# Mixer phase: V projection, gMLP and output-projection head re-interleaved with the stick-breaking attention units, with new step counts, weight order and PSUM pools

A Trainium2 kernel in Tile, reviewed for correctness before it was run.

## The reference

~~~python
import math
import jax, jax.numpy as jnp
from jax import lax
import numpy as np
D_MODEL = 1024
BATCH = 1
SEQ = 512
DEPTH = 2
D_MIX = D_MODEL
D_A = D_MIX // 2
D_B = D_MIX - D_A
G_A = 8
DG_A = D_A // G_A
H_B = 8
DH_B = D_B // H_B
CHUNK = 128
Q_BLOCK = 128
PROJ_COLS = 2 * D_A + 3 * D_B
PEER_HEADS = 8
PEER_DK = 128
PEER_HALF = PEER_DK // 2
N_KEYS = 128
N_EXPERTS = N_KEYS * N_KEYS
PEER_TOPK = 16
PEER_TOK_BLOCK = 128
EPS = 1e-6
kernel_name = "hybrid_gmlp_stickbreak_peer_adaln"
def rms_norm(x, g):
    xf = x.astype(jnp.float32)
    y = xf * lax.rsqrt(jnp.mean(xf * xf, axis=-1, keepdims=True) + EPS)
    return (y * g.astype(jnp.float32)).astype(x.dtype)
def group_rms_norm(x, g, n_groups):
    shp = x.shape
    xg = x.reshape(shp[:-1] + (n_groups, shp[-1] // n_groups))
    xf = xg.astype(jnp.float32)
    y = xf * lax.rsqrt(jnp.mean(xf * xf, axis=-1, keepdims=True) + EPS)
    y = y.reshape(shp) * g.astype(jnp.float32)
    return y.astype(x.dtype)
def chunked_gmlp(u, v, w_s, b_s):
    B, T, _ = v.shape
    nc = T // CHUNK
    vg = v.reshape(B, nc, CHUNK, G_A, DG_A).astype(jnp.float32)
    mu = jnp.mean(vg, axis=-1, keepdims=True)
    var = jnp.mean(jnp.square(vg - mu), axis=-1, keepdims=True)
    vn = ((vg - mu) * lax.rsqrt(var + EPS)).astype(v.dtype)
    w_causal = jnp.tril(w_s)
    s = jnp.einsum("gts,bnsgd->bntgd", w_causal, vn)
    s = s + jnp.transpose(b_s)[None, None, :, :, None]
    return u * s.reshape(B, T, D_A)
def stick_breaking_attention(q, k, v):
    B, H, T, d = q.shape
    scale = 1.0 / math.sqrt(d)
    outs = []
    for i in range(T // Q_BLOCK):
        t0 = i * Q_BLOCK
        kend = t0 + Q_BLOCK
        qb = q[:, :, t0:kend]
        kb = k[:, :, :kend]
        vb = v[:, :, :kend]
        z = jnp.einsum("bhtd,bhsd->bhts", qb, kb).astype(jnp.float32) * scale
        t_idx = t0 + jnp.arange(Q_BLOCK)[:, None]
        s_idx = jnp.arange(kend)[None, :]
        mask = s_idx < t_idx
        log1m = jnp.where(mask, jax.nn.log_sigmoid(-z), 0.0)
        tail = lax.cumsum(log1m, axis=3, reverse=True) - log1m
        a = jnp.where(mask, jnp.exp(jax.nn.log_sigmoid(z) + tail), 0.0)
        outs.append(jnp.einsum("bhts,bhsd->bhtd", a.astype(v.dtype), vb))
    return jnp.concatenate(outs, axis=2)
def peer_layer(h, w_q, k1, k2, u_tab, v_tab):
    B, T, D = h.shape
    q = jnp.einsum("btd,dk->btk", h, w_q).reshape(B, T, PEER_HEADS, PEER_DK)
    q1, q2 = q[..., :PEER_HALF], q[..., PEER_HALF:]
    s1 = jnp.einsum("bthd,nd->bthn", q1, k1)
    s2 = jnp.einsum("bthd,nd->bthn", q2, k2)
    v1, i1 = lax.top_k(s1, PEER_TOPK)
    v2, i2 = lax.top_k(s2, PEER_TOPK)
    cand = (v1[..., :, None] + v2[..., None, :]).reshape(B, T, PEER_HEADS, PEER_TOPK * PEER_TOPK)
    cidx = (i1[..., :, None] * N_KEYS + i2[..., None, :]).reshape(B, T, PEER_HEADS, PEER_TOPK * PEER_TOPK)
    sc, pos = lax.top_k(cand, PEER_TOPK)
    eidx = jnp.take_along_axis(cidx, pos, axis=-1)
    g = jax.nn.softmax(sc.astype(jnp.float32), axis=-1).astype(h.dtype)
    n_blk = (B * T) // PEER_TOK_BLOCK
    HK = PEER_HEADS * PEER_TOPK
    h_blk = h.reshape(n_blk, PEER_TOK_BLOCK, D)
    idx_blk = eidx.reshape(n_blk, PEER_TOK_BLOCK, HK)
    g_blk = g.reshape(n_blk, PEER_TOK_BLOCK, HK)
    def eval_block(args):
        hb, ib, gb = args
        ue = jnp.take(u_tab, ib, axis=0)
        act = jax.nn.gelu(jnp.einsum("tkd,td->tk", ue, hb))
        ve = jnp.take(v_tab, ib, axis=0)
        return jnp.einsum("tk,tkd->td", gb * act, ve)
    y = lax.map(eval_block, (h_blk, idx_blk, g_blk))
    return y.reshape(B, T, D)
def setup_inputs(seed: int = 0) -> dict:
    key = jax.random.key(seed)
    ks = jax.random.split(key, 20)
    f = jnp.float32
    L = DEPTH
    x = jax.random.normal(ks[0], (BATCH, SEQ, D_MODEL), f)
    c = jax.random.normal(ks[1], (BATCH, D_MODEL), f)
    ada_w = jax.random.normal(ks[2], (L, D_MODEL, 6 * D_MODEL), f) * (0.5 * D_MODEL ** -0.5)
    ada_b = jax.random.normal(ks[3], (L, 6 * D_MODEL), f) * 0.02
    norm1_g = 1.0 + 0.02 * jax.random.normal(ks[4], (L, D_MODEL), f)
    norm2_g = 1.0 + 0.02 * jax.random.normal(ks[5], (L, D_MODEL), f)
    w_in = jax.random.normal(ks[6], (L, D_MODEL, PROJ_COLS), f) * D_MODEL ** -0.5
    sgu_w = jax.random.normal(ks[7], (L, G_A, CHUNK, CHUNK), f) * CHUNK ** -0.5
    sgu_b = 1.0 + 0.02 * jax.random.normal(ks[8], (L, G_A, CHUNK), f)
    out_norm_a = 1.0 + 0.02 * jax.random.normal(ks[9], (L, D_A), f)
    out_norm_b = 1.0 + 0.02 * jax.random.normal(ks[10], (L, D_B), f)
    w_out = jax.random.normal(ks[11], (L, D_MIX, D_MODEL), f) * D_MIX ** -0.5
    peer_wq = jax.random.normal(ks[12], (L, D_MODEL, PEER_HEADS * PEER_DK), f) * D_MODEL ** -0.5
    peer_k1 = jax.random.normal(ks[13], (L, N_KEYS, PEER_HALF), f) * PEER_HALF ** -0.5
    peer_k2 = jax.random.normal(ks[14], (L, N_KEYS, PEER_HALF), f) * PEER_HALF ** -0.5
    peer_u = jax.random.normal(ks[15], (L, N_EXPERTS, D_MODEL), f) * D_MODEL ** -0.5
    peer_v = jax.random.normal(ks[16], (L, N_EXPERTS, D_MODEL), f) * PEER_HEADS ** -0.5
    final_g = 1.0 + 0.02 * jax.random.normal(ks[17], (D_MODEL,), f)
    return {"x": x, "c": c, "ada_w": ada_w, "ada_b": ada_b, "norm1_g": norm1_g,
            "norm2_g": norm2_g, "w_in": w_in, "sgu_w": sgu_w, "sgu_b": sgu_b,
            "out_norm_a": out_norm_a, "out_norm_b": out_norm_b, "w_out": w_out,
            "peer_wq": peer_wq, "peer_k1": peer_k1, "peer_k2": peer_k2,
            "peer_u": peer_u, "peer_v": peer_v, "final_g": final_g}
def reference(x, c, ada_w, ada_b, norm1_g, norm2_g, w_in, sgu_w, sgu_b,
              out_norm_a, out_norm_b, w_out, peer_wq, peer_k1, peer_k2,
              peer_u, peer_v, final_g):
    B, T, D = x.shape
    c_act = jax.nn.silu(c)
    for l in range(DEPTH):
        mod = jnp.einsum("bd,de->be", c_act, ada_w[l]) + ada_b[l]
        sh1, sc1, gt1, sh2, sc2, gt2 = [m[:, None, :] for m in jnp.split(mod, 6, axis=-1)]
        h = rms_norm(x, norm1_g[l]) * (1.0 + sc1) + sh1
        proj = jnp.einsum("btd,dc->btc", h, w_in[l])
        u_a = jax.nn.gelu(proj[..., :D_A])
        v_a = jax.nn.gelu(proj[..., D_A:2 * D_A])
        q_b = proj[..., 2 * D_A:2 * D_A + D_B]
        k_b = proj[..., 2 * D_A + D_B:2 * D_A + 2 * D_B]
        v_b = proj[..., 2 * D_A + 2 * D_B:]
        y_a = chunked_gmlp(u_a, v_a, sgu_w[l], sgu_b[l])
        to_heads = lambda z: z.reshape(B, T, H_B, DH_B).transpose(0, 2, 1, 3)
        y_b = stick_breaking_attention(to_heads(q_b), to_heads(k_b), to_heads(v_b))
        y_b = y_b.transpose(0, 2, 1, 3).reshape(B, T, D_B)
        y_mix = jnp.concatenate([group_rms_norm(y_a, out_norm_a[l], G_A),
                                 group_rms_norm(y_b, out_norm_b[l], H_B)], axis=-1)
        x = x + gt1 * jnp.einsum("btc,cd->btd", y_mix, w_out[l])
        h2 = rms_norm(x, norm2_g[l]) * (1.0 + sc2) + sh2
        x = x + gt2 * peer_layer(h2, peer_wq[l], peer_k1[l], peer_k2[l], peer_u[l], peer_v[l])
    return rms_norm(x, final_g)
_drawn_inputs = setup_inputs
def setup_inputs(seed=0):
    import zlib
    import numpy as np
    out = dict(_drawn_inputs(seed))
    spreads = {}
    factors = {'norm1_g': 4.634,
     'norm2_g': 4.761,
     'sgu_b': 8.0,
     'out_norm_a': 6.804,
     'out_norm_b': 6.781,
     'final_g': 2.866}
    for name, (base, spread) in spreads.items():
        noise = np.random.default_rng([zlib.crc32(name.encode()), seed]).standard_normal(out[name].shape)
        drawn = base * np.exp(spread * noise) if base else spread * noise
        out[name] = __import__('jax').numpy.asarray(drawn.astype(out[name].dtype))
    for name, factor in factors.items():
        out[name] = (out[name] * factor).astype(out[name].dtype)
    return out
~~~

## The kernel before

This version passed the check below.

Parts that the change does not touch are left out, as marked.

~~~python
from collections import deque
from contextlib import ExitStack
import concourse.bass as bass
import concourse.tile as tile
from concourse import mybir
from concourse._compat import with_exitstack
from concourse.masks import make_identity
F32 = mybir.dt.float32
F32R = mybir.dt.float32r
F16 = mybir.dt.float16
BF16 = mybir.dt.bfloat16
U32 = mybir.dt.uint32
I32 = mybir.dt.int32
AF = mybir.ActivationFunctionType
ALU = mybir.AluOpType
AX = mybir.AxisListType
PSUM = bass.MemoryType.PSUM
DRAM = bass.MemoryType.DRAM
P = 128
L = 2
NC = 8
T = 512
H = 8
NK = 128
EPS = 1e-6
PRE = 60
RAW1 = 5
RAW2 = 3
GAB = 3
AHEAD = 5
SDELAY = 4.0
SEND = 0.0
HP = 50
LAG2, LAG3 = 1, 1
RCUT = 2
TAIL = 2
SIDES = [["p1"], ["g0", "p2"], ["p3", "g1"], ["g2", "g3"]]
ADA_AFTER = [[0, 4, 0, 4, 0, 4, 2, 2, 2] + [2] * 4 + [2] * 8 + [2, 3] * 4, [0] * 2 + [2] * 6 + [1] * 20]
TD = 384
GSC = 8192.0
NEG = -3.0e38
ROWS = [16, 8, 5, 4, 3, 2, 2, 2] + [1] * 8
STARTS = [sum(ROWS[:i]) for i in range(16)]
NCAND = sum(ROWS)
class Stream:
    def __init__(self, tc, raw, part, entries, dma_ahead, prep_ahead, start=None):
        self.tc, self.nc = tc, tc.nc
        self.raw, self.part = deque(raw), part
        self.src, self.loaded, self.ready, self.plain = deque(entries), deque(), deque(), deque()
        self.da, self.pa = dma_ahead, prep_ahead
        self.start, self.held, self.preps = start, RAW1 if start else 0, 3 if start else 0
    def _load(self):
        kind, ap = self.src.popleft()
        r = self.raw[0].tile([P, 1024], F32, tag="raw", name="raw")
        self.raw.rotate(-1)
        r = r[:, : ap.shape[-1]]
        if self.held:
            self.held -= 1
            self.start("dma", self.nc.gpsimd.dma_start(r, ap))
        else:
            self.nc.sync.dma_start(r, ap)
        if kind == "a":
            self.plain.append(r)
        else:
            self.loaded.append((kind, r))
    def _prep(self):
        kind, r = self.loaded.popleft()
        pool = self.part[kind]
        hi = pool.tile([P, 1024], F32R, tag=f"{kind}hi", name=f"{kind}hi")
        lo = pool.tile([P, 1024], F32R, tag=f"{kind}lo", name=f"{kind}lo")
        with self.tc.high_priority(offset=HP):
            n = r.shape[-1]
            i = self.nc.scalar.activation(hi[:, :n], r, AF.Copy)
            j = self.nc.vector.tensor_sub(lo[:, :n], r, hi.bitcast(F32)[:, :n])
        if self.preps:
            self.preps -= 1
            late = "" if self.preps else "2"
            self.start("act" + late, i)
            self.start("dve" + late, j)
        self.ready.append((hi, lo))
    def fill(self):
        while True:
            if self.loaded and len(self.ready) < self.pa and self.loaded[0][0] in self.part:
                self._prep()
            elif self.src and len(self.loaded) + len(self.plain) < self.da:
                self._load()
            else:
                return
    def get_plain(self):
# ... lines 90 to 93 left out
        return r
    def get(self):
        if not self.ready:
            while not self.loaded:
# ... lines 98 to 103 left out
def tile_trunk(ctx, tc, a, dbg=None):
    nc = tc.nc
    V, S, G, PE = nc.vector, nc.scalar, nc.gpsimd, nc.tensor
    table = [None]
    def table_set(name):
        table[0] = tc.keep_in_program_order(S.preload_act_table_set(name)).ins.name
    LN_EXP = "natural_log_exp_and_others"
    def rsqrt(out, sums, n, m, t, cut=1):
        w = out.shape[-1] // cut
        parts = [slice(i * w, (i + 1) * w) for i in range(cut)]
        idx = lambda x, q: x[:, q] if len(x.shape) == 2 else x
        steps = [
            lambda q: act(idx(out, q), idx(sums, q), AF.Ln, scale=1.0 / n, bias=eps),
# ... lines 117 to 125 left out
    def act(out, in_, func, **kw):
        i = S.activation(out, in_, func, **kw)
        tc.add_manual_dep(i.ins, table[0], mybir.DependencyInfo(mybir.DependencyClass.NoSync, mybir.DependencyReason.DATA), reason="table set")
        return i
    def after(i, name):
        tc.add_manual_dep(i.ins, name, mybir.DependencyInfo(mybir.DependencyClass.NoSync, mybir.DependencyReason.DATA), reason="order")
    def dump(name, t):
        if dbg is not None and name in dbg:
            nc.sync.dma_start(dbg[name], t)
    const = ctx.enter_context(tc.tile_pool(name="const", bufs=1))
    keep = ctx.enter_context(tc.tile_pool(name="keep", bufs=1))
    rawp = ctx.enter_context(tc.tile_pool(name="rawp", bufs=RAW1))
    wp = ctx.enter_context(tc.tile_pool(name="wp", bufs=3))
    dram = ctx.enter_context(tc.tile_pool(name="dram", bufs=1, space=DRAM))
    ones = const.tile([P, P], F32, name="ones")
    G.memset(ones, 1.0)
    negones = const.tile([P, P], F32, name="negones")
    G.memset(negones, -1.0)
    negtri = const.tile([P, P], F32, name="negtri")
    G.affine_select(out=negtri, in_=negones, pattern=[[-1, P]], compare_op=ALU.is_ge, fill=0.0, base=0, channel_multiplier=1)
    negones_r = const.tile([P, P], F32R, name="negones_r")
    S.activation(negones_r, negones, AF.Copy)
    negtri_r = const.tile([P, P], F32R, name="negtri_r")
    S.activation(negtri_r, negtri, AF.Copy)
    blk = const.tile([P, P], F32, name="blk")
    G.memset(blk, 0.0)
    G.memset(blk[0:64, 0:64], 1.0)
    G.memset(blk[64:128, 64:128], 1.0)
    eps = const.tile([P, 1], F32, name="eps")
    G.memset(eps, EPS)
    ident = const.tile([P, P], F16, name="ident")
    make_identity(nc, ident)
    ident32 = const.tile([P, P], F32, name="ident32")
    make_identity(nc, ident32)
    identb = const.tile([P, P], BF16, name="identb")
    make_identity(nc, identb)
    hide = const.tile([P, P], BF16, name="hide")
    G.memset(hide, -1.0e30)
    G.affine_select(out=hide, in_=hide, pattern=[[-1, P]], compare_op=ALU.is_ge, fill=0.0, base=0, channel_multiplier=1)
    ioT = const.tile([P, NK, 2], F16, name="ioT")
    G.iota(ioT, pattern=[[1, NK], [0, 2]], base=0, channel_multiplier=0, allow_small_or_imprecise_dtypes=True)
    xT = keep.tile([P, NC, T], F32, name="xT")
    gv = keep.tile([P, 5, NC], F32, name="gv")
    nc.gpsimd.dma_start(gv, a["gv"])
    ong = keep.tile([P, L, NC], F32, name="ong")
    nc.gpsimd.dma_start(ong, a["ong"])
    adab = keep.tile([P, L, 48], F32, name="adab")
    nc.gpsimd.dma_start(adab, a["ada_b"])
    ca = keep.tile([P, NC], F32, name="ca")
    nc.sync.dma_start(ca, a["cT"])
    t1 = keep.tile([P, NC], F32, name="t1")
# ... lines 177 to 181 left out
    mod = [keep.tile([P, 48], F32, name=f"mod{l}") for l in range(L)]
    svec = [keep.tile([P, 2, NC], F32, name=f"svec{l}") for l in range(L)]
    hhi = keep.tile([P, NC, T], F32R, name="hhi")
    hlo = keep.tile([P, NC, T], F32R, name="hlo")
    hhi32 = hhi.bitcast(F32)
    SECTIONS = [
# ... lines 188 to 190 left out
    row_kept = dram.tile([P, 1024], F32, name="row_kept")
    class Ada:
        def __init__(self, l, tiles, pool, tmp, psum, tag):
            self.todo, self.tiles, self.behind = deque(SECTIONS[l]), tiles, None
            self.row = pool.tile([P, 1024], F32, name="row")
            self.junk = pool.tile([P, 1024], BF16, name="junkm")
# ... lines 197 to 199 left out
            for e in range(2):
                d = tmp.tile([P, 4, P], F32, tag="sq", name="diag", bufs=4)
                V.tensor_tensor(d, ident32.unsqueeze(1).to_broadcast([P, 4, P]), ca[:, 4 * e : 4 * e + 4].unsqueeze(2).to_broadcast([P, 4, P]), op=ALU.mult)
                ps = psum.tile([P, T], F32, tag=tag, name="rowps")
# ... lines 204 to 220 left out
        def finish(self, l, s, c, n):
            q = slice(s * 8 + c, s * 8 + c + n)
            V.tensor_add(mod[l][:, q], mod[l][:, q], adab[:, l, q])
            if s in (1, 4):
                k = s // 3
                V.scalar_tensor_tensor(svec[l][:, k, c : c + n], mod[l][:, q], 1.0, gv[:, 2 * k + l, c : c + n], ALU.add, ALU.mult)
    def run(gen):
        for _ in gen:
            pass
    rstd = keep.tile([P, T], F32, name="rstd")
    tails = {}
    class Rms:
        def __init__(self, tmp, psum, tag, sq_tag=None, pairs=3):
            self.pairs = pairs
            self.kw = dict(tag=sq_tag) if sq_tag else dict(tag="sq", bufs=4)
            self.tmp, self.ps, self.n, self.sq = tmp, psum.tile([P, T], F32, tag=tag, name="ssq"), 0, None
        def step(self, c):
            sq = self.tmp.tile([P, T], F32, name="sq", **self.kw)
            square = S.activation(sq, xT[:, c, :], AF.Square).ins.name
            if self.sq is None and self.n < self.pairs:
                self.sq = sq
                return square
            if self.sq is not None:
                V.tensor_add(sq, sq, self.sq)
            PE.matmul(self.ps, ones, sq, start=(self.n == 0), stop=(c == NC - 1))
            self.sq, self.n = None, self.n + 1
            if c == NC - 1:
                m, t = (self.tmp.tile([P, T], F32, name="sq", **self.kw) for _ in range(2))
                rsqrt(rstd, self.ps, 1024.0, m, t, RCUT)
            return square
    def modulated(l, k, tmp, chunks=range(NC)):
        for c in chunks:
            h = tmp.tile([P, T], F32, tag="sq", name="hpre", bufs=4)
# ... lines 254 to 264 left out
    def mixer(l, ws):
        with ExitStack() as st:
            mx = st.enter_context(tc.tile_pool(name="mx", bufs=1))
            tmp = st.enter_context(tc.tile_pool(name="mxt", bufs=2))
            pj = st.enter_context(tc.tile_pool(name="pj", bufs=3, space=PSUM))
            pz = st.enter_context(tc.tile_pool(name="pz", bufs=2, space=PSUM))
            py = st.enter_context(tc.tile_pool(name="py", bufs=1, space=PSUM))
            ad = Ada(l, ws.get_plain, mx, tmp, pj, "pj")
            if l:
                modulated(l, 0, tmp)
                ad.behind = tails["dve2"]
            gets = [0]
            def wget():
                t = ws.get()
                for _ in range(ADA_AFTER[l][gets[0]]):
                    ad.tile()
                gets[0] += 1
                return t
            wT = mx.tile([P, 8, P], F32, name="wT")
            nc.gpsimd.dma_start(wT, a["sgu_w"][l])
            G.affine_select(out=wT, in_=wT, pattern=[[0, 8], [1, P]], compare_op=ALU.is_ge, fill=0.0, base=0, channel_multiplier=-1)
            bT = mx.tile([P, 4, P], F32, name="bT")
            nc.gpsimd.dma_start(bT, a["sgu_b"][l])
            va = mx.tile([P, 4, T], F32, name="va")
            vb = mx.tile([P, 4, T], F32, name="vb")
            uT = mx.tile([P, 4, T], F32, name="uT")
            qT, kT = [None] * 4, [None] * 4
            yb = mx.tile([P, 4, T], F32, name="yb")
            y = [uT[:, c, :] for c in range(4)] + [yb[:, c, :] for c in range(4)]
            def natural(dst, func):
                ps = [pj.tile([P, T], F32, tag="pj", name="pnat") for _ in range(3)] + [py.tile([P, T], F32, tag="y", name="pnat")]
                for pr in range(4):
                    w = wget()
                    for cc in range(2):
                        c = 2 * pr + cc
                        ww = slice(cc * T, (cc + 1) * T)
                        for tb in range(4):
# ... lines 302 to 305 left out
                            if tb % 2 == 1:
                                yield
                for tb in range(4):
                    S.activation(dst[:, tb, :], ps[tb], func)
            def block(dst, func, scale=1.0):
                w = wget()
                ps = pj.tile([P, T], F32, tag="pj", name="pblk")
                for c in range(NC):
                    mm3(ps, w, c, c, c == 0, c == NC - 1)
                    if c % 2 == 1:
                        yield
                S.activation(dst, ps, func, scale=scale)
            def front():
                for c in range(NC):
                    nc.sync.dma_start(xT[:, c, :], a["xT"][:, c, :])
                rms = Rms(tmp, py, "y")
                for c in range(NC):
                    rms.step(c)
                for _ in range(4):
                    ad.tile()
                pn = [pj.tile([P, T], F32, tag="pj", name="pnat") for _ in range(3)] + [py.tile([P, T], F32, tag="y", name="pnat")]
                pu = [pz.tile([P, 2, T], F32, tag="z", name="pu") for _ in range(2)]
                pu = [pu[j // 2][:, j % 2, :] for j in range(3)]
                for pr in range(4):
                    modulated(0, 0, tmp, (2 * pr, 2 * pr + 1))
                    w, wu = wget(), wget()
                    for cc in range(2):
                        c = 2 * pr + cc
# ... lines 334 to 348 left out
            if l == 0:
                front()
            else:
                run(natural(va, AF.Gelu_apprx_tanh))
            for tb in range(4):
                v3 = va[:, tb, :].rearrange("p (g d) -> p g d", g=8)
                mu = tmp.tile([P, 8], F32, tag="mu", name="mu")
# ... lines 356 to 358 left out
                sq = tmp.tile([P, T], F32, tag="sq", name="sqv", bufs=4)
                S.activation(sq, va[:, tb, :], AF.Square)
                if tb == 0:
                    vs = mx.tile([P, 4, 8], F32, name="vs")
                V.tensor_reduce(vs[:, tb, :], sq.rearrange("p (g d) -> p g d", g=8), axis=AX.X, op=ALU.add)
            for j in range(3 if l == 0 else 0, 4):
                run(block(uT[:, j, :], AF.Gelu_apprx_tanh))
            table_set(LN_EXP)
            rs, m, t = (mx.tile([P, 4, 8], F32, name=f"rs{k}") for k in range(3))
# ... lines 368 to 371 left out
            if l == 0:
                dump("va", va)
                dump("uT", uT)
            def group_rms(c):
                sq = tmp.tile([P, T], F32, tag="sq", name="sqg", bufs=4)
                V.tensor_mul(sq, y[c], y[c])
                ps = pj.tile([P, T], F32, tag="pj", name="gss")
                PE.matmul(ps, blk, sq, start=True, stop=True)
                r = tmp.tile([P, T], F32, tag="gr", name="gr")
                m, t = (tmp.tile([P, T], F32, tag="sq", name="sqg", bufs=4) for _ in range(2))
                rsqrt(r, ps, 64.0, m, t)
                V.scalar_tensor_tensor(y[c], y[c], ong[:, l, c : c + 1], r, ALU.mult, ALU.mult)
            def split_y(c):
                S.activation(hhi[:, c, :], y[c], AF.Copy)
                V.tensor_sub(hlo[:, c, :], y[c], hhi32[:, c, :])
            run(natural(vb, AF.Copy))
            def gmlp(j):
                ps = pj.tile([P, T], F32, tag="pj", name="psg")
                for n in range(4):
# ... lines 391 to 393 left out
                sg = tmp.tile([P, 4, P], F32, tag="sq", name="sg", bufs=4)
                V.tensor_tensor(sg, ps.rearrange("p (n t) -> p n t", n=4), bT[:, j : j + 1, :].to_broadcast([P, 4, P]), op=ALU.add)
                V.tensor_mul(y[j], y[j], sg.rearrange("p n t -> p (n t)"))
                yield
                group_rms(j)
                yield
            def qk(j):
                qT[j] = mx.tile([P, T], F32, tag="qT", name="qT", bufs=2)
                kT[j] = mx.tile([P, T], F32, tag="kT", name="kT", bufs=2)
                yield from block(qT[j], AF.Copy, 0.125)
                yield from block(kT[j], AF.Copy)
            run(qk(0))
            UN = [[(3, 0), (2, P)], [(1, 0)], [(0, 0)]]
            units = [(j, u) for j in range(4) for u in range(3)]
            state = {}
            ypair = [None] * 4
            NB = LAG2 + 3
            def head_rows(e):
                return slice(64 * e, 64 * e + 64)
            def s1(k):
                j, u = units[k]
                n = sum(T - P * i for i, _ in UN[u])
                z = pz.tile([P, 2, T], F32, tag="z", name="z")
# ... lines 417 to 423 left out
                pt = tmp.tile([P, 2, T], F32, tag="pt", name="pt", bufs=1)
# ... lines 425 to 427 left out
                V.scalar_tensor_tensor(pt[:, :, :n], z[:, :, :n], 0.0, pt[:, :, :n], ALU.max, ALU.add)
                w, bufs = (T, 1) if u == 2 else (T - P, 3)
                ph = tmp.tile([P, 2, w], F32R, tag=f"ph{w}", name="ph", bufs=bufs)
                pl = tmp.tile([P, 2, w], F32R, tag=f"pl{w}", name="pl", bufs=bufs)
                S.activation(ph[:, :, :n], pt[:, :, :n], AF.Copy)
                V.tensor_sub(pl[:, :, :n], pt[:, :, :n], ph.bitcast(F32)[:, :, :n])
                p3 = None
                if u == 0:
                    p3 = tmp.tile([P, 2, P], F32, tag="p3", name="p3", bufs=2)
                    V.tensor_copy(p3, pt[:, :, 0:P])
                state[k] = [z, n, p3, [ph, pl], None]
            def s2(k):
                j, u = units[k]
# ... lines 441 to 444 left out
                for i, o in UN[u]:
                    w = T - P * i
                    for k2 in range(k - u, k + 1):
                        for i2, o2 in UN[units[k2][1]]:
# ... lines 449 to 451 left out
                            split = w2 > P
                            for x in state[k2][3] if split else [state[k2][2]]:
                                for e in range(2):
                                    PE.matmul(z[:, e, o + w - w2 : o + w], negones_r if split else negones, x[:, e, o2 : o2 + w2], start=False, stop=True, skip_group_check=True)
                at = tmp.tile([P, 2, T], F32, tag="at", name="at", bufs=2)
                act(at[:, :, :n], z[:, :, :n], AF.Exp)
                state[k][4] = at
            def s3(k):
                j, u = units[k]
                if u == 0:
                    ypair[j] = py.tile([P, T], F32, tag="y", name="ypair")
                for i, o in UN[u]:
                    for e in range(2):
                        h = 2 * j + e
                        PE.matmul(ypair[j][head_rows(e), i * P :], vb[:, i, h * 64 : (h + 1) * 64], state[k][4][:, e, o : o + T - P * i], start=(i == 3), stop=(i == 0), skip_group_check=True)
                if u == 2:
                    S.activation(y[4 + j], ypair[j], AF.Copy)
                    group_rms(4 + j)
                    for c in {2: (0, 1, 2, 4, 5, 6), 3: (3, 7)}.get(j, ()):
                        split_y(c)
            def side(j):
                for x in SIDES[j]:
                    yield from (gmlp if x[0] == "g" else qk)(int(x[1]))
            sides = [side(j) for j in range(4)]
            def out_head():
                pout = pz.tile([P, 2, T], F32, tag="z", name="pout")
                for d in range(2):
                    head.append((d, wget(), pout[:, d, :]))
                for c in (0, 1, 2, 4, 5, 6, 3):
                    for _, w, ps in head:
                        mm3(ps, w, c, c, c == 0, False)
                    yield
            head = []
            oh = out_head()
            N = len(units)
            for k in range(N + LAG2 + LAG3):
                if k < N:
                    if k % 3 == 0 and k:
                        run(sides[k // 3 - 1])
                    s1(k)
                elif k == N:
                    run(sides[3])
                if 0 <= k - LAG2 < N:
                    s2(k - LAG2)
                if 0 <= k - LAG2 - LAG3 < N:
                    s3(k - LAG2 - LAG3)
                if k < N:
                    for _ in range(4):
                        next(sides[k // 3], None)
                else:
                    for _ in range(4):
                        next(oh, None)
            run(oh)
            rms = Rms(tmp, py, "y")
            def out_block(d, ps):
                V.scalar_tensor_tensor(xT[:, d, :], ps, mod[l][:, 16 + d : 17 + d], xT[:, d, :], ALU.mult, ALU.add)
                rms.step(d)
            for _, w, ps in head:
                mm3(ps, w, 7, 7, False, True)
            for d, _, ps in head:
                out_block(d, ps)
            for d in range(2, NC):
                w, ps = wget(), pj.tile([P, T], F32, tag="pj", name="pout")
# ... lines 515 to 520 left out
    PG, NG = list(range(PRE // 4)), list(range(PRE // 4, NK // 4))
    ORDER = []
    for i in range(NK // 4):
        k = sum(1 for b in ORDER[::4] if b >= PRE)
        g = NG[k] if k < min(len(NG), (i * len(NG)) // (NK // 4) + 1) else PG[i - k]
        ORDER += range(4 * g, 4 * g + 4)
    def peer(l, ws, part):
        gd = dram.tile([NK // 4, P, TD // 32, P], F32, name=f"gd{l}")
        sp = dram.tile([PRE, P, TD], F32, name=f"sp{l}")
        with ExitStack() as outer:
            rk = outer.enter_context(tc.tile_pool(name="rk", bufs=1))
            hs = rk.tile([P, 1024], F32, name="hs")
            eid = rk.tile([P, P], I32, name="eid")
            gs = rk.tile([P, P], F32, name="gs")
# ... lines 535 to 540 left out
    def route_phase(l, ws, st, gd, sp, hs, eid, gs):
            r1 = st.enter_context(tc.tile_pool(name="r1", bufs=1))
            psA = st.enter_context(tc.tile_pool(name="psA", bufs=3, space=PSUM))
            tv = r1.tile([P, 4, 8, 2, 16], F32, name="tv")
            ti = r1.tile([P, 4, 8, 2, 16], U32, name="ti")
            kb = r1.tile([P, 256], F32, name="kb")
# ... lines 547 to 550 left out
            def prefill():
                b = prefilled[0]
                prefilled[0] += 1
                w = ws.get()
                ps = psA.tile([P, T], F32, tag="A", name="pA")
                for c in range(NC):
                    mm3(ps[:, :TD], w, c, c, c == 0, c == NC - 1, TD)
                    yield
                ga = r1.tile([P, TD], F32, tag="ga", name="ga", bufs=GAB)
                S.activation(ga, ps[:, :TD], AF.Gelu_apprx_tanh)
                nc.scalar.dma_start(sp[b], ga)
            with ExitStack() as s1:
                tmp = s1.enter_context(tc.tile_pool(name="rt", bufs=2))
                psS = s1.enter_context(tc.tile_pool(name="psS", bufs=4, space=PSUM))
                modulated(l, 1, tmp)
                first = [(ws.get(), psA.tile([P, T], F32, tag="A", name="pq")) for _ in range(2)]
# ... lines 567 to 569 left out
                for h in range(H):
                    if h < 2:
                        ps = first[h][1]
                    else:
                        w = ws.get()
                        ps = psA.tile([P, T], F32, tag="A", name="pq")
                        for c in range(NC):
                            mm3(ps, w, c, c, c == 0, c == NC - 1)
                    qh = tmp.tile([P, T], F32, tag="qh", name="qh")
                    S.activation(qh, ps, AF.Copy)
                    for t2 in (1, 0):
                        sc = psS.tile([P, 2, 256], F32, tag="S", name="sc")
# ... lines 582 to 584 left out
                        ss = tmp.tile([P, 4, P], F32, tag="ss", name="ss", bufs=4)
                        S.activation(ss, sc.rearrange("p a (b n) -> p (a b) n", b=2), AF.Copy)
                        for r in range(4):
                            tb, b = 2 * t2 + r // 2, r % 2
# ... lines 589 to 594 left out
                    if h == 0:
                        for half in range(2):
                            ph = psS.tile([P, 4, P], F32, tag="S", name="ph")
                            for c in range(4):
                                m = 4 * half + c
                                PE.matmul(ph[:, c, :], hhi32[:, m, TD:], ident32, start=True, stop=False)
                                PE.matmul(ph[:, c, :], hlo.bitcast(F32)[:, m, TD:], ident32, start=False, stop=True)
                            S.activation(hs[:, half * T : (half + 1) * T], ph, AF.Copy)
                    if h % 2 == 1:
                        run(prefill())
            if l == 0:
                dump("tv", tv)
                dump("ti", ti)
            with ExitStack() as s2:
                cs = s2.enter_context(tc.tile_pool(name="cs", bufs=1))
                tmp = s2.enter_context(tc.tile_pool(name="ct", bufs=1))
                oh = s2.enter_context(tc.tile_pool(name="oh", bufs=2))
                stg = s2.enter_context(tc.tile_pool(name="stg", bufs=2))
                psG = s2.enter_context(tc.tile_pool(name="psG", bufs=3, space=PSUM))
                psT = s2.enter_context(tc.tile_pool(name="psT", bufs=2, space=PSUM))
                stE = cs.tile([P, 16, P], F16, name="stE")
                ioJ = cs.tile([P, 16, P], F16, name="ioJ")
                for i in range(16):
                    G.memset(stE[:, i, :], float(STARTS[i]))
                    G.memset(ioJ[:, i, :], float(i))
                idx = [None] * 4
                def tree(t, out, op=ALU.add):
                    for n in (8, 4, 2):
                        V.tensor_tensor(t[:, 0:n, :], t[:, 0:n, :], t[:, n : 2 * n, :], op=op)
                    V.tensor_tensor(out, t[:, 0, :], t[:, 1, :], op=op)
                def route(tb):
                    i1 = cs.tile([P, 16, 8], F16, tag="i1", name="i1")
                    i2 = cs.tile([P, 16, 8], F16, tag="i2", name="i2")
                    V.tensor_copy(i1, ti[:, tb, :, 0, :].rearrange("p h i -> p i h"))
                    V.tensor_copy(i2, ti[:, tb, :, 1, :].rearrange("p h i -> p i h"))
                    d1 = cs.tile([P, 16, 8], F16, tag="d1", name="d1")
                    V.tensor_copy(d1[:, 0, :], i1[:, 0, :])
                    V.tensor_sub(d1[:, 1:16, :], i1[:, 1:16, :], i1[:, 0:15, :])
                    cand = tmp.tile([P, 8, NCAND], F32, tag="cand", name="cand")
# ... lines 634 to 636 left out
                    V.tensor_tensor(cand[:, :, STARTS[8] :], tv[:, tb, :, 0, 8:16], tv[:, tb, :, 1, 0:1].to_broadcast([P, 8, 8]), op=ALU.add)
                    yield 2.0
                    sc = tmp.tile([P, 8, 16], F32, tag="sc2", name="sc2")
                    ps = tmp.tile([P, 8, 16], U32, tag="pos", name="pos")
# ... lines 641 to 648 left out
                    ex = tmp.tile([P, 8, 16], F32, tag="ex", name="ex")
                    V.tensor_tensor(ex, sc, sc[:, :, 0:1].to_broadcast([P, 8, 16]), op=ALU.subtract)
                    S.activation(ex, ex, AF.Exp)
                    pf = tmp.tile([P, 1, P], F16, tag="pf", name="pf")
                    V.tensor_copy(pf[:, 0, :], ps.rearrange("p h k -> p (h k)"))
                    pk = tmp.tile([P, 4, P], F16, tag="pk", name="pk", bufs=1)
                    ge = tmp.tile([P, 16, P], F16, tag="ge", name="ge")
# ... lines 656 to 659 left out
                    ex1 = tmp.tile([P, 16, P], F16, tag="ex1", name="ex1")
# ... lines 661 to 666 left out
                    bb = tmp.tile([P, 1, P], F16, tag="bb", name="bb")
# ... lines 668 to 671 left out
                    ex2 = tmp.tile([P, 16, P], F16, tag="ex1", name="ex2")
# ... lines 673 to 679 left out
                    sm = tmp.tile([P, 8], F32, tag="sm", name="sm")
# ... lines 681 to 694 left out
                    pt = psT.tile([P, 4, P], F32, tag="T", name="pt")
                    for k in range(4):
                        PE.matmul(pt[:, k, :], pk[:, k, :], ident, start=True, stop=True)
                    it = cs.tile([P, 4, P], F16, tag="it", name="it", bufs=2)
# ... lines 699 to 701 left out
                def build(tb):
                    for q in range(4):
                        sg = stg.tile([P, NK, 32], F32, tag="sg", name="sg")
                        for e in range(2):
# ... lines 706 to 709 left out
                            o1 = oh.tile(pairs, F16, tag="o1", name="o1")
                            o2 = oh.tile(pairs, F16, tag="o2", name="o2", bufs=1)
                            gh = oh.tile(pairs, F16, tag="gh", name="gh")
                            gl = oh.tile(pairs, F16, tag="gl", name="gl")
# ... lines 714 to 719 left out
                            for t4 in range(4):
                                pg = psG.tile([P, 4, NK], F32, tag="G", name="pg")
# ... lines 722 to 735 left out
                TOTAL = (4 * 22.0 + 24 * 4.4) / 0.93
                bg = routing()
                spent, first = 0.0, prefilled[0]
                while prefilled[0] < PRE:
                    for q, _ in enumerate(prefill()):
                        want = TOTAL * (prefilled[0] - 1 - first + (q + 1) / 8) / (PRE - first)
                        while spent < want:
# ... lines 743 to 745 left out
                            spent += k
                run(bg)
    def dense_phase(l, ws, part, st, gd, sp, hs, eid, gs):
            vp = st.enter_context(tc.tile_pool(name="vp", bufs=3))
            gp = st.enter_context(tc.tile_pool(name="gp", bufs=2))
            wk = st.enter_context(tc.tile_pool(name="wk", bufs=2))
            rows = st.enter_context(tc.tile_pool(name="rows", bufs=5))
            pa = st.enter_context(tc.tile_pool(name="pa", bufs=2, space=PSUM))
            pv = st.enter_context(tc.tile_pool(name="pv", bufs=1, space=PSUM))
            part["v"] = vp
            gts = {}
            def load_g(g):
                gts[g] = gt = gp.tile([P, TD // 32, 4, 32], F32, tag="gt", name="gt")
                nc.sync.dma_start(gt.rearrange("p q j t -> p q (j t)"), gd[g])
            load_g(ORDER[0] // 4)
            rawd = st.enter_context(tc.tile_pool(name="rawd", bufs=RAW2))
            ws.raw = deque([rawp] * RAW1 + [rawd] * RAW2)
            ws.fill()
            ys = wk.tile([P, 1024], F32, name="ys", bufs=1)
            dots = wk.tile([P, P], F32, name="dots", bufs=1)
            wsp = wk.tile([P, P], F32, name="wsp", bufs=1)
            junk = wk.tile([P, 1024], BF16, name="junk", bufs=1)
            def gather(table, k, held=False):
                r = rows.tile([P, 1024], F32, tag="rows", name="rows")
                if held:
                    tc.keep_in_program_order(V.memset(r[:, 0:1], 0.0))
                tails["dma"] = G.indirect_dma_start(out=r, out_offset=None, in_=table, in_offset=bass.IndirectOffsetOnAxis(ap=eid[:, k : k + 1], axis=0)).ins.name
                return r
            def chosen():
                NB = 4
# ... lines 776 to 779 left out
                def v(k):
                    r = gather(a[f"v{l}"], k)
                    if k == 0:
                        V.tensor_scalar_mul(ys, r, wsp[:, 0:1])
                    else:
                        tc.keep_in_program_order(V.scalar_tensor_tensor(ys, r, wsp[:, k : k + 1], ys, ALU.mult, ALU.add))
                for q in range(NB + 1):
                    for j in range(n):
                        if q < NB:
                            u(q * n + j)
                            yield 1.2
                        if q > 0:
                            v((q - 1) * n + j)
                            yield 1.2
                    if q < NB:
                        sl = slice(q * n, (q + 1) * n)
                        S.activation(wsp[:, sl], dots[:, sl], AF.Gelu_apprx_tanh)
                        V.tensor_mul(wsp[:, sl], wsp[:, sl], gs[:, sl])
            def background():
                yield from chosen()
            total = 256 * 1.2
            slots = NK + NK - PRE
            bg = background()
            prog = [0.0, 0.0]
            def slot(f):
                prog[0] += f
                while prog[1] < total * (prog[0] - SDELAY) / (slots - SDELAY - SEND):
                    k = next(bg, None)
                    if k is None:
                        break
                    prog[1] += k
            def hidden(b):
                ga = wk.tile([P, TD], F32, tag="ga", name="gar", bufs=AHEAD)
                if b < PRE:
                    nc.sync.dma_start(ga, sp[b])
                else:
                    w = ws.get()
                    ps = pa.tile([P, T], F32, tag="A", name="pA2")
                    for c in range(NC):
# ... lines 819 to 823 left out
            def weights(b, ga):
                g, j = b // 4, b % 4
                if g not in gts:
                    load_g(g)
                g3 = ga.rearrange("p (q t) -> p q t", t=32)
                V.tensor_mul(g3, g3, gts[g][:, :, j, :])
                whi = wk.tile([P, TD], F32R, tag="whi", name="whi", bufs=3)
                wlo = wk.tile([P, TD], F32R, tag="wlo", name="wlo", bufs=3)
                S.activation(whi, ga, AF.Copy)
                V.tensor_sub(wlo, ga, whi.bitcast(F32))
                return whi, wlo
            yp = [[pv.tile([P, T], F32, tag=f"Y{2 * tb + e}", name="yp") for e in range(2)] for tb in range(TD // P)]
# ... lines 836 to 843 left out
            for i in range(NK):
                if i + AHEAD - 1 < NK:
                    hid.append(hidden(ORDER[i + AHEAD - 1]))
                if hid:
                    nxt.append(weights(*hid.pop(0)))
                cur = nxt.pop(0)
                ws.da = min(RAW1 + RAW2 - 2, RAW1 - 1 + i // 2)
                vt = ws.get()
                slot(1.0)
                if i < NK - TAIL:
                    for tb in range(TD // P):
                        mix(i, tb, cur, vt)
                else:
                    last.append((i, cur, vt))
            run(bg)
            yn = []
            for tb in range(TD // P):
                for i, cur, vt in last:
                    mix(i, tb, cur, vt)
                y = rows.tile([P, 1024], F32, tag="rows", name="yn")
                S.activation(y[:, 0:T], yp[tb][0], AF.Copy)
                V.tensor_copy(y[:, T:], yp[tb][1])
                yn.append(y)
            yn.append(ys)
            rms = Rms(rows, pa, "A", "rows", pairs=0)
            table_set(LN_EXP)
            for c in range(NC):
                ps = pv.tile([P, T], F32, tag=f"Y{c % 6}", name="pT")
# ... lines 872 to 875 left out
            del part["v"]
            ws.raw = None
    for l in range(L):
        part = {"w": wp}
        entries, rest = [], [a["ada_w"][t] for t in SECTIONS[l]]
        tiles = [a["w_all"][l, k] for k in range(28)]
        if l == 0:
            entries = [("a", t) for t in rest[:4]]
            del rest[:4]
            tiles[0:7] = [x for k in range(4) for x in (tiles[k], a["w_u"][k])]
        for k, t in enumerate(tiles):
            entries.append(("w", t))
            entries += [("a", t) for t in rest[: ADA_AFTER[l][k]]]
            del rest[: ADA_AFTER[l][k]]
        assert not rest
        for h in range(H):
            entries.append(("w", a["w_all"][l, 28 + h]))
            if h % 2 == 1:
                entries.append(("w", a["ut"][l, h // 2]))
        entries += [("w", a["ut"][l, b]) for b in range(H // 2, PRE)]
        for i in range(NK + AHEAD - 1):
            if i < NK and ORDER[i] >= PRE:
                entries.append(("w", a["ut"][l, ORDER[i]]))
            if i >= AHEAD - 1:
                b = ORDER[i - AHEAD + 1]
                entries.append(("v", a[f"v{l}"][b * P : (b + 1) * P, :]))
        ws = Stream(tc, [rawp], part, entries, RAW1 - 1, 2, (lambda k, i: after(i, tails[k])) if l else None)
        mixer(l, ws)
        peer(l, ws, part)
# ... lines 905 to 907 left out
def layout(x, c, ada_w, ada_b, norm1_g, norm2_g, w_in, sgu_w, sgu_b, out_norm_a, out_norm_b, w_out, peer_wq, peer_k1, peer_k2, peer_u, peer_v, final_g):
    import numpy as np
    A = lambda v: np.asarray(v)
# ... lines 911 to 920 left out
    def blocks(w):
        n = w.shape[1] // P
        return w.reshape(NC, P, n, P).transpose(2, 1, 0, 3).reshape(n, P, 1024)
    def natural(w):
        return w.reshape(4, 2, P, T).transpose(0, 2, 1, 3).reshape(4, P, 1024)
    allw = []
    for l in range(L):
        w = w_in[l]
        q, k = blocks(w[:, 1024:1536]), blocks(w[:, 1536:2048])
        qk = np.stack([q, k], axis=1).reshape(8, P, 1024)
        allw.append(np.concatenate([natural(w[:, 512:1024]), blocks(w[:, 0:512]), natural(w[:, 2048:2560]), qk, blocks(w_out[l]), blocks(peer_wq[l])]))
    r["w_all"] = np.stack(allw)
    r["sgu_w"] = sgu_w.transpose(0, 3, 1, 2)
    r["sgu_b"] = np.repeat(sgu_b.reshape(L, 4, 2, P).transpose(0, 2, 1, 3), 64, axis=1)
# ... lines 935 to 941 left out
def kernel(**inputs):
    import concourse.bacc as _bacc
    from concourse.bass_utils import run_bass_kernel_spmd as _run
    arrays = layout(**inputs)
    nc = _bacc.Bacc("TRN2", target_bir_lowering=False, num_devices=1)
    aps = {k: nc.dram_tensor(f"in_{k}", v.shape, mybir.dt.from_np(v.dtype), kind="ExternalInput").ap() for k, v in arrays.items()}
    aps["out"] = nc.dram_tensor("out_y", (P, NC, T), F32, kind="ExternalOutput").ap()
# ... lines 949 to 954 left out
~~~

## The change

The change fills the tensor engine's gaps during attention. It moves the natural-layout V projection out of the serial prologue into the side work of the first three units, brings the gMLP groups forward, and uses the last three units and the drain for the head of the output projection. `STEPS` sets how much side work follows each unit, and the weight stream is reordered so that the first q/k pair arrives before the V weights. The output head takes two `pj` banks instead of a `pz` pair, and the last group norm moves to the `py` bank so that it does not compete with them.

~~~diff
--- before.py
+++ after.py
@@ -33,9 +33,10 @@
 HP = 50
 LAG2, LAG3 = 1, 1
 RCUT = 2
 TAIL = 2
-SIDES = [["p1"], ["g0", "p2"], ["p3", "g1"], ["g2", "g3"]]
+SIDES = [["vb", "p1"], ["g0", "p2", "g1"], ["p3", "g2", "g3"], ["oh"]]
+STEPS = [4, 5, 8] + [4] * 6 + [2, 2, 2, 2, 2]
 ADA_AFTER = [[0, 4, 0, 4, 0, 4, 2, 2, 2] + [2] * 4 + [2] * 8 + [2, 3] * 4, [0] * 2 + [2] * 6 + [1] * 20]
 TD = 384
 GSC = 8192.0
 NEG = -3.0e38
@@ -371,21 +372,20 @@
                 V.tensor_tensor(v3, v3, rs[:, tb, :].unsqueeze(2).to_broadcast([P, 8, 64]), op=ALU.mult)
             if l == 0:
                 dump("va", va)
                 dump("uT", uT)
-            def group_rms(c):
+            def group_rms(c, pool=pj, tag="pj"):
                 sq = tmp.tile([P, T], F32, tag="sq", name="sqg", bufs=4)
                 V.tensor_mul(sq, y[c], y[c])
-                ps = pj.tile([P, T], F32, tag="pj", name="gss")
+                ps = pool.tile([P, T], F32, tag=tag, name="gss")
                 PE.matmul(ps, blk, sq, start=True, stop=True)
                 r = tmp.tile([P, T], F32, tag="gr", name="gr")
                 m, t = (tmp.tile([P, T], F32, tag="sq", name="sqg", bufs=4) for _ in range(2))
                 rsqrt(r, ps, 64.0, m, t)
                 V.scalar_tensor_tensor(y[c], y[c], ong[:, l, c : c + 1], r, ALU.mult, ALU.mult)
             def split_y(c):
                 S.activation(hhi[:, c, :], y[c], AF.Copy)
                 V.tensor_sub(hlo[:, c, :], y[c], hhi32[:, c, :])
-            run(natural(vb, AF.Copy))
             def gmlp(j):
                 ps = pj.tile([P, T], F32, tag="pj", name="psg")
                 for n in range(4):
                     for e in range(2):
@@ -465,44 +465,43 @@
                         h = 2 * j + e
                         PE.matmul(ypair[j][head_rows(e), i * P :], vb[:, i, h * 64 : (h + 1) * 64], state[k][4][:, e, o : o + T - P * i], start=(i == 3), stop=(i == 0), skip_group_check=True)
                 if u == 2:
                     S.activation(y[4 + j], ypair[j], AF.Copy)
-                    group_rms(4 + j)
-                    for c in {2: (0, 1, 2, 4, 5, 6), 3: (3, 7)}.get(j, ()):
-                        split_y(c)
-            def side(j):
-                for x in SIDES[j]:
-                    yield from (gmlp if x[0] == "g" else qk)(int(x[1]))
-            sides = [side(j) for j in range(4)]
+                    group_rms(4 + j, *((py, "y") if j == 3 else ()))
+                    if j >= 2:
+                        split_y(4 + j)
             def out_head():
-                pout = pz.tile([P, 2, T], F32, tag="z", name="pout")
+                for c in (0, 4, 1, 5, 2, 3):
+                    split_y(c)
                 for d in range(2):
-                    head.append((d, wget(), pout[:, d, :]))
-                for c in (0, 1, 2, 4, 5, 6, 3):
+                    head.append((d, wget(), pj.tile([P, T], F32, tag="pj", name="pout")))
+                for c in (0, 4, 1, 5, 2, 3, 6):
                     for _, w, ps in head:
                         mm3(ps, w, c, c, c == 0, False)
                     yield
+            def side(j):
+                for x in SIDES[j]:
+                    if x == "vb":
+                        yield from natural(vb, AF.Copy)
+                    elif x == "oh":
+                        yield from out_head()
+                    else:
+                        yield from (gmlp if x[0] == "g" else qk)(int(x[1]))
             head = []
-            oh = out_head()
+            sides = [side(j) for j in range(4)]
             N = len(units)
             for k in range(N + LAG2 + LAG3):
                 if k < N:
                     if k % 3 == 0 and k:
                         run(sides[k // 3 - 1])
                     s1(k)
-                elif k == N:
-                    run(sides[3])
                 if 0 <= k - LAG2 < N:
                     s2(k - LAG2)
                 if 0 <= k - LAG2 - LAG3 < N:
                     s3(k - LAG2 - LAG3)
-                if k < N:
-                    for _ in range(4):
-                        next(sides[k // 3], None)
-                else:
-                    for _ in range(4):
-                        next(oh, None)
-            run(oh)
+                for _ in range(STEPS[k]):
+                    next(sides[min(k // 3, 3)], None)
+            run(sides[3])
             rms = Rms(tmp, py, "y")
             def out_block(d, ps):
                 V.scalar_tensor_tensor(xT[:, d, :], ps, mod[l][:, 16 + d : 17 + d], xT[:, d, :], ALU.mult, ALU.add)
                 rms.step(d)
@@ -877,9 +876,9 @@
             ws.raw = None
     for l in range(L):
         part = {"w": wp}
         entries, rest = [], [a["ada_w"][t] for t in SECTIONS[l]]
-        tiles = [a["w_all"][l, k] for k in range(28)]
+        tiles = [a["w_all"][l, k] for k in (*range(8), 12, 13, *range(8, 12), *range(14, 28))]
         if l == 0:
             entries = [("a", t) for t in rest[:4]]
             del rest[:4]
             tiles[0:7] = [x for k in range(4) for x in (tiles[k], a["w_u"][k])]
~~~

## The check

The check is the build for the chip, then a run in the instruction-level simulator with its race detector on. The run must end, and the outputs must be finite and agree with the reference within bounds. The ways it can end:

A. it passes
B. a data race: two accesses to the same memory (SBUF, PSUM or DRAM) that nothing orders, a PSUM bank conflict among them
C. a semaphore race: a wait that different increments can meet, or an increment or clear that is not ordered with a wait and can change what the wait sees
D. deadlock or hang: instructions wait on each other for ever, whether the build finds the cycle, the simulator stops, or the run times out
E. NaN or inf turns up in an output or on the way
F. wrong values: finite, but they differ from the reference by more than the check allows
G. a read of memory that was never written or still holds another tile's data, or an access out of bounds
H. the build refuses the kernel: no space, an operand or instruction that the hardware rules do not allow, or a check of the builder such as low-precision accumulation
I. the chip stops the program with an error

## The review, before the run

**Weight order.** `w_all` holds v 0-3, u 4-7, vb 8-11, q/k pairs 12-19 and w_out 20-27. The code now consumes `run(qk(0))` (12, 13), then vb (8-11), then p1 to p3 (14-19), then w_out. The list `(*range(8), 12, 13, *range(8, 12), *range(14, 28))` matches. Layer 0 still has 29 entries against 29 in `ADA_AFTER[0]`. Safe.

**PSUM space.** `pj` has 3 banks, `pz` 2×2 and `py` 1, which makes eight; a bank is 2 KiB per partition (the Trainium skill, "PSUM — Partial Sum Buffer"). No pool grew. Safe.

**Output head.** `sides[3]` starts at k=9, after `run(sides[2])` has traced p3, g2 and g3. `s3(2)` and `s3(5)` have written y[4] and y[5] by then. `split_y(6)` is traced in `s3(8)` at k=10, and chunk 6 is the seventh step, at k=12. `split_y(7)` comes at k=13, before the closing `mm3(ps, w, 7, 7, False, True)`. All eight chunks are split once. The overwrites of `hhi` and `hlo` follow the last q/k matmuls in code order. Safe.

**Banks at the end.** `head` holds two `pj` slots and the third serves the `gss` of j=2. For j=3, `gss` in `py` follows the copy out of `ypair[3]`, and `ssq` comes after it. Safe.

**STEPS length.** 3+6+5 = 14 = N+LAG2+LAG3. Safe.

**V projection against its first reader.** This place deserves the least trust. `vb` is written only by `S.activation(dst[:, tb, :], ps[tb], func)`, after all the loops in `natural`. The loops are 4 `pr` × 2 `cc` × 4 `tb`, with a yield at `if tb % 2 == 1`. That gives two yields per chunk and 16 in all. The copies into `vb` are therefore traced by the 17th `next`.

Trip by trip:
- k=0: `s1(0)`, then 4 steps.
- k=1: `s1(1)`, `s2(0)`, then 5 steps, 9 in total.
- k=2: `s1(2)`, `s2(1)`, `s3(0)`, and only then 8 more steps, 17 in total.

`s3(0)` is traced after 9 of the 17 steps, with natural halfway through chunk 4. Its first matmul reads `vb[:, 3, ...]` for `i=3`, and nothing in this mixer call has written `vb`. The budget 4+5 would suffice only if `natural` yielded once per chunk (8+1). The old `run(natural(vb, AF.Copy))` hid the count, because it finished the generator before any unit ran.

Tile takes dependencies from code order, so no edge makes `s3(0)` wait for the copies. The edge points the other way: the copy into `vb[:, 3, :]` must wait for the earlier read.

The bank makes this worse. `natural`'s fourth accumulator is `py.tile([P, T], F32, tag="y", name="pnat")`, first written in step 2, and `py` has `bufs=1`. `ypair[j] = py.tile([P, T], F32, tag="y", name="ypair")` needs the same slot at its first write, which is that same `s3(0)` matmul. The slot is freed only after the last accessor of `ps[3]`, the copy into `vb[:, 3, :]`.

The cycle is:
- the `s3(0)` matmul waits for the release of slot `y`;
- the release waits for the copy of `ps[3]` into `vb[:, 3, :]`;
- the copy waits for the `s3(0)` read of `vb[:, 3]`.

Reordering ready work cannot break it, because every member waits on another. It arises already in layer 0.

The main alternative is that the read of a tile that nothing has written yet is refused. Without the slot cycle, the matmul would read never-written bytes. Numerics are otherwise the same matmuls with a different chunk order.

Chances: A 5%, B 1%, C 1%, D 55%, E 4%, F 3%, G 25%, H 5%, I 1%.

Forecast: D

## The result

The version deadlocked.

~~~text
DeadlockException: Deadlock detected!
Tile ypair_888 (needed by I-889, InstMatmult from kernel.py::466) is waiting for a slot of tag 'y' of pool 'py' (bufs=1); all of that tag's slots are held by pnat_748.
Tile at_1063 (needed by I-1064, InstActivation from kernel.py::128) is waiting for a slot of tag 'at' (without tag= or offset=, a tile's tag is its name) of pool 'mxt' (bufs=2); all of that tag's slots are held by at_805, at_886.
Tile z_1122 (needed by I-1123, InstMatmult from kernel.py::420) is waiting for a slot of tag 'z' (without tag= or offset=, a tile's tag is its name) of pool 'pz' (bufs=2); all of that tag's slots are held by z_1029, z_862.
Tile whi_1311 (needed by I-1313, InstActivation from kernel.py::74) is waiting for a slot of tag 'whi' (without tag= or offset=, a tile's tag is its name) of pool 'wp' (bufs=3); all of that tag's slots are held by whi_1097, whi_1176, whi_993.
Tile raw_1762 (needed by I-1763, InstDMACopy from kernel.py::62) is waiting for a slot of tag 'raw' (without tag= or offset=, a tile's tag is its name) of pool 'rawp' (bufs=5); all of that tag's slots are held by raw_1309, raw_1386, raw_1560, raw_1574, raw_1756.
If the tiles on a line above must be live at the same time, raise bufs= for their tag or give some of them another tag.
  line 948, in kernel: with tile.TileContext(nc, schedule_with_timeline_sim=True) as tc:
~~~

## The repair

A later version passed the same check. Against the failing version:

~~~diff
--- before.py
+++ after.py
@@ -29,19 +29,19 @@
 GAB = 3
 AHEAD = 5
 SDELAY = 4.0
 SEND = 0.0
 HP = 50
 LAG2, LAG3 = 1, 1
 RCUT = 2
 TAIL = 2
 SIDES = [["vb", "p1"], ["g0", "p2", "g1"], ["p3", "g2", "g3"], ["oh"]]
-STEPS = [4, 5, 8] + [4] * 6 + [2, 2, 2, 2, 2]
+STEPS = [8, 9, 8] + [4] * 6 + [2, 2, 2, 2, 2]
 ADA_AFTER = [[0, 4, 0, 4, 0, 4, 2, 2, 2] + [2] * 4 + [2] * 8 + [2, 3] * 4, [0] * 2 + [2] * 6 + [1] * 20]
 TD = 384
 GSC = 8192.0
 NEG = -3.0e38
 ROWS = [16, 8, 5, 4, 3, 2, 2, 2] + [1] * 8
 STARTS = [sum(ROWS[:i]) for i in range(16)]
 NCAND = sum(ROWS)
 class Stream:
     def __init__(self, tc, raw, part, entries, dma_ahead, prep_ahead, start=None):
@@ -466,18 +466,19 @@
                         PE.matmul(ypair[j][head_rows(e), i * P :], vb[:, i, h * 64 : (h + 1) * 64], state[k][4][:, e, o : o + T - P * i], start=(i == 3), stop=(i == 0), skip_group_check=True)
                 if u == 2:
                     S.activation(y[4 + j], ypair[j], AF.Copy)
                     group_rms(4 + j, *((py, "y") if j == 3 else ()))
                     if j >= 2:
                         split_y(4 + j)
             def out_head():
                 for c in (0, 4, 1, 5, 2, 3):
                     split_y(c)
+                ws.pa = 1
                 for d in range(2):
                     head.append((d, wget(), pj.tile([P, T], F32, tag="pj", name="pout")))
                 for c in (0, 4, 1, 5, 2, 3, 6):
                     for _, w, ps in head:
                         mm3(ps, w, c, c, c == 0, False)
                     yield
             def side(j):
                 for x in SIDES[j]:
                     if x == "vb":
@@ -501,18 +502,19 @@
                 for _ in range(STEPS[k]):
                     next(sides[min(k // 3, 3)], None)
             run(sides[3])
             rms = Rms(tmp, py, "y")
             def out_block(d, ps):
                 V.scalar_tensor_tensor(xT[:, d, :], ps, mod[l][:, 16 + d : 17 + d], xT[:, d, :], ALU.mult, ALU.add)
                 rms.step(d)
             for _, w, ps in head:
                 mm3(ps, w, 7, 7, False, True)
+            ws.pa = 2
             for d, _, ps in head:
                 out_block(d, ps)
             for d in range(2, NC):
                 w, ps = wget(), pj.tile([P, T], F32, tag="pj", name="pout")
                 for c in range(NC):
                     mm3(ps, w, c, c, c == 0, c == 7)
                 out_block(d, ps)
             ws.raw, ws.da = deque([rawp]), RAW1 - 1
             if l == 0:
~~~

## Which parts matter

Each of these was run through the same check:

- only the part of the repair at lines 38 to 38 (from `STEPS = [4, 5, 8] + [4] * 6 + [2, 2, 2, 2, 2]`) of the failing version: passed the check
- only the part of the repair at lines 475 to 475 (from `for d in range(2):`) of the failing version: deadlocked, as before
- only the part of the repair at lines 510 to 510 (from `for d, _, ps in head:`) of the failing version: deadlocked, as before

## Why

**The cause.** `run(natural(vb, AF.Copy))` used to finish before any attention unit. The change turned it into side work, advanced by `for _ in range(STEPS[k])` with `STEPS = [4, 5, 8] + [4] * 6 + [2, 2, 2, 2, 2]`. That budget is too small before the first reader of `vb`.

`natural` yields at `if tb % 2 == 1`: 4 `pr` × 2 `cc` × 2 gives 16 yields. The copies `S.activation(dst[:, tb, :], ps[tb], func)` follow the loops, so the 17th `next` emits them. Trip 0 gives 4 steps and trip 1 gives 5. Trip 2 calls `s1(2)`, `s2(1)` and `s3(0)` before its own 8 steps. So `s3(0)` stands in the code after 9 steps, and the copies come 8 steps later.

**Code order.**
1. `natural` makes its fourth accumulator in `py`, tag `y`, in trip 0, and writes it in step 2.
2. `s3(0)` makes `ypair[0]` in the same tag, and its first matmul (`i=3`) reads `vb[:, 3, ...]`.
3. The copy of `ps[3]` into `vb[:, 3, :]` comes at step 17.

**The cycle.** `py` has `bufs=1`. The matmul at 2 waits for the slot held by the tile from 1. That tile is released only after its last reader, the copy at 3. The copy overwrites bytes that the matmul at 2 reads earlier in code order, so it waits for that matmul.

**The message.** "Tile ypair_888 … waiting for a slot of tag 'y' of pool 'py' (bufs=1)", held by `pnat_748`, is this pair. With one slot and first writes in code order, the holder must be the `y` tile just before `ypair`, which is the one from `natural(vb)`.

Two more lines follow, taking numbers as code order. `at_886` directly precedes `ypair_888`, as `s2(1)` precedes `s3(0)`, so `at_805` is from `s2(0)`. `s3(0)` reads `at_805` and `s3(1)` reads `at_886`, and neither has run, so the third, `at_1063` of `s2(2)`, finds both slots taken. `z_862` lies between `at_805` and `at_886`, hence from `s1(2)`, and its `Exp` is what `at_1063` is for. `z_1029` is then from `s1(3)`, and `z_1122` of `s1(4)` has no slot.

**The repair.** `STEPS = [8, 9, 8] …` gives 8 + 9 = 17 steps before `s3(0)`. The copies are then traced before the read, and the accumulator's last reader stands before `ypair`. Both backward edges are gone. Alone, this line passed the check, values included, so it cures the order and does not merely silence the builder. The margin is zero: 16 steps would trace every matmul of `natural` but no copy (not run).

`ws.pa = 1` and `ws.pa = 2` are not needed to cure this failure. Each alone still deadlocked, and `STEPS` alone passed without them.

**Not settled.** The message does not print the edge from the `s3(0)` read to the copy. It is inferred: without it the copy could run, free `y`, and let `ypair` in. It also does not show why the three `whi` and five `raw` tiles that it names are still held; that they go with the cause rests on the `STEPS` run. Nor does it name the layer; the count is the same in both, and layer 0 is built first. What `ws.pa` is good for is not shown.

## On a chip

The build stops with the exception, so no program reaches a chip. If those waits were emitted as they stand, the engines would wait on each other for ever: the Trainium skill, "Debugging Trainium Hangs", lists an unsatisfiable set of dependencies or semaphore waits as a cause of hangs. The fault itself is in the code order, since `s3(0)` asks for `vb` before anything has written it, so it is not a mere objection of the checker.

## The review in hindsight

The review was right in letter and cause. The deciding step was the trip-by-trip count, "`s3(0)` is traced after 9 of the 17 steps", joined with the observation that `natural` and `ypair` share the one slot of tag `y`. The tool's first `Tile` line names exactly that waiter and holder, and the repair's 8 + 9 equals the 17 that the review derived.

Choosing between D and G rested on the link "the copy into `vb[:, 3, :]` must wait for the earlier read". The review stated it from the rule that dependencies follow code order and did not point to a line. The message does not print that edge either, but the deadlock would not close without it, so the step holds. The alternative that the review kept open, a refusal of a read without a writer, did not come first.

## What to carry to other kernels

When straight-line code becomes a generator advanced by a step table, count its yields, add one for the code after the last yield, and compare that with the steps granted before the first consumer in code order. Here 17 were needed and 9 were given. Check also whether the producer holds a single-slot tag that the consumer needs: a consumer traced too early then waits for the slot, while the producer's copy into what the consumer reads waits for the consumer.
